# Transformer layer with two gated attention branches and top-k key selection

A Trainium2 kernel in Tile, and a series of changes to it. Each change is traced through the code, then its result is given.

The kernel projects a normalised sequence of 528 positions, scores keys with 16 index heads, masks all but the top 132 keys per query, runs two sets of eight attention heads, and gates, mixes and projects the result. Weights arrive by DMA in `raw` tiles; the scalar and vector engines split them into `hi` and `lo` parts, and the tensor engine adds three products of those parts in PSUM. A queue of `Unit` objects runs this ahead: `advance` splits the next unit and bounds the one behind it while the current one is multiplied. Attention work waits as closures in `pending` and is stepped between projections. Pools are opened and closed in phases over the same bytes, and Tile places every semaphore from the recorded accesses.

## The inputs

The reference program's inputs, by name, type and shape:

~~~text
x: float32 [1, 512, 2048]
meta_tokens: float32 [16, 2048]
rel_bias: float32 [32, 16]
pre_norm_w: float32 [1, 2048]
w_in: float32 [1, 2048, 11600]
kv_norm_w: float32 [1, 256]
w_uk: float32 [1, 256, 8, 128]
w_uv: float32 [1, 256, 8, 128]
idx_k_norm_w: float32 [1, 64]
idx_k_norm_b: float32 [1, 64]
diff_lambda: float32 [1, 4, 64]
diff_subln_w: float32 [1, 128]
w_o_a: float32 [1, 1024, 2048]
w_o_b: float32 [1, 1024, 2048]
w_out: float32 [1, 2048, 2048]
post_norm_w: float32 [1, 2048]
~~~

## The kernel

This version passes the check below. Parts that the changes do not touch are left out, as marked.

~~~python
from contextlib import ExitStack
import numpy as np
import concourse.bass as bass
import concourse.tile as tile
from concourse import mybir
from concourse.masks import make_identity
from concourse import bass_isa
from concourse._compat import with_exitstack
F32 = mybir.dt.float32
F32R = mybir.dt.float32r
F16 = mybir.dt.float16
BF16 = mybir.dt.bfloat16
I32 = mybir.dt.int32
AF = mybir.ActivationFunctionType
ALU = mybir.AluOpType
AX = mybir.AxisListType
PSUM = bass.MemoryType.PSUM
P = 128
D = 2048
KT = D // P
NM = 16
SEQ = 512
T = NM + SEQ
TH = T // 2
NH = 8
NIH = 16
NB = SEQ // P
NKB = [NM + P * (b + 1) for b in range(NB)]
NLB = [max(n, 256) for n in NKB]
TOPK = min(256, T // 4)
EPS = 1e-6
LAM_INIT = 0.2
A_SCALE = 128.0 ** -0.5
B_SCALE = 0.125
IW_SCALE = 1.0 / 32.0
NF = 656
NEG = -1.0e30
TAKEN = -3.4e38
DENIED = -1.0e38
PAD = -2.0e38
OFF_QA, OFF_CKV, OFF_ZA, OFF_IQ, OFF_IK = 0, 1024, 1280, 2304, 3328
OFF_QB, OFF_KB, OFF_VB, OFF_ZB, OFF_GA, OFF_GB = 3408, 4432, 5456, 6480, 7504, 9552
TILES = ([("ckv", j, OFF_CKV + P * j) for j in range(2)] + [("ik", 0, OFF_IK)]
# ... lines 44 to 50 left out
NFIRST = 5
EXP1 = 2.0 ** 23
SFIELD, UFIELD = 203.0, 51.0
MBUF = 10
NDIRECT = 4
OUT_ORDER = (1, 2, 6, 7, 5, 3, 4)
TIDX = {(n, j): i - NFIRST for i, (n, j, _) in enumerate(TILES)}
def f32(ap):
    return ap.bitcast(F32)
@with_exitstack
def layer_kernel(ctx, tc, xt_d, xn_d, cols_d, w0_d, wi_d, wkv_d, wo_d, wout_d, lam_d, post_d,
                 oh_d, rb_d, out_d):
    nc = tc.nc
    fscr = nc.dram_tensor("bias_by_distance", [NIH, NF], F32, kind="Internal")
    frep = nc.dram_tensor("bias_rows", [NIH, P, NF], F32, kind="Internal")
    HB = [P, 512]
    uscr = [nc.dram_tensor(f"u{k}_f32", HB, F32, kind="Internal").ap() for k in range(KT)]
    oscr = [nc.dram_tensor(f"o{i}_f32", HB, F32, kind="Internal").ap() for i in range(2 * NH)]
    gscr = [nc.dram_tensor(f"og{i}_f32", HB, F32, kind="Internal").ap() for i in range(2 * NH)]
    sscr = [[nc.dram_tensor(f"sg{a}_{c}", HB, F32, kind="Internal").ap() for c in range(KT)] for a in range(2)]
    tscr = [nc.dram_tensor(f"wout_t{i + 1}", [8, P, 1024], F32, kind="Internal").ap() for i in range(4)]
    msq = nc.dram_tensor("o_sumsq", [NH, 512], F32, kind="Internal").ap()
    rsq = nc.dram_tensor("o_rstd", [NH, 512], F32, kind="Internal").ap()
    const = ctx.enter_context(tc.tile_pool(name="const", bufs=1))
    wpool = ctx.enter_context(tc.tile_pool(name="wpool", bufs=2))
    opool = ctx.enter_context(tc.tile_pool(name="opool", bufs=1))
    upool = ctx.enter_context(tc.tile_pool(name="upool", bufs=1))
    ps = ctx.enter_context(tc.tile_pool(name="ps", bufs=4, space=PSUM))
    ident = const.tile([P, P], F32, name="ident")
    make_identity(nc, ident)
    ones = const.tile([P, P], F32, name="ones")
    nc.vector.memset(ones, 1.0)
    eps = const.tile([P, 1], F32, name="eps")
    nc.vector.memset(eps, EPS)
    cols = const.tile([P, 21], F32, name="cols")
    nc.scalar.dma_start(cols, cols_d)
    gsub = const.tile([P, 1], F32, name="gsub")
    nc.vector.tensor_scalar(gsub, cols[:, 20:21], 1.0 - LAM_INIT, None, op0=ALU.mult)
    pscale = const.tile([P, 2], F32, name="pscale")
    gs = const.tile([P, KT], F32, name="gs")
    uexp = const.tile([P, 2], F32, name="uexp")
    uH, uL = [None] * KT, [None] * KT
    def psum():
        return ps.tile([P, 512], F32, tag="a", name="acc")
    def squares(src, dst):
        junk = wpool.tile([P, 1024], BF16, tag="junk", name="junk", bufs=1)
# ... lines 97 to 103 left out
    def over_rows(ssq):
        r = wpool.tile([P, 16], F32, tag="rows", name="rows", bufs=4)[:, :ssq.shape[1]]
        nc.gpsimd.partition_all_reduce(r, ssq, P, bass_isa.ReduceOp.max)
        return r
    def power_of_two(r, exps):
        e = wpool.tile([P, 2], F32, tag="exp", name="exp", bufs=3)
# ... lines 110 to 114 left out
        sc = wpool.tile([P, 2], I32, tag="scale", name="scale", bufs=6)
# ... lines 116 to 119 left out
    def exps_with(dst, un, less=0.0):
        nc.vector.tensor_scalar(dst, un.bitcast(I32), (UFIELD - 127.0 - less) * EXP1, None, op0=ALU.add)
    def convert(src, shape, slots=None):
        raw = (wpool if slots is None else state["rawpool"]).tile(shape, F32, tag="raw", name="raw", bufs=4 if slots is None else 2)
# ... lines 124 to 126 left out
        hi = wpool.tile(shape, F32R, tag="hi", name="hi", bufs=2)
        nc.scalar.copy(hi, raw)
        lo = wpool.tile(shape, F32R, tag="lo", name="lo", bufs=2)
        nc.vector.tensor_sub(lo, raw, f32(hi))
        return hi, lo
    def split_parts(raw, slots):
        parts = [pool.tile([P, 512], F32R, tag=tag, name="wt") for pool, tag in slots]
        for i in range(2):
            nc.scalar.copy(parts[i], raw[:, i, :])
            nc.vector.tensor_sub(parts[2 + i], raw[:, i, :], f32(parts[i]))
        return parts[:2], parts[2:]
    def split16(hi, lo, src, s):
        nc.scalar.activation(hi, src, AF.Copy, scale=s)
        nc.vector.scalar_tensor_tensor(lo, src, s, hi, op0=ALU.mult, op1=ALU.subtract)
    def raw_tile():
        state["raws"] += 1
        if state["raws"] % 3 == 0 and "rawx" in state:
            return state["rawx"].tile([P, 8, P], F32, tag="rawx", name="raw", bufs=2)
        return wpool.tile([P, 8, P], F32, tag="raw", name="raw", bufs=4)
    class Unit:
        def __init__(self, n, j):
            self.key, self.raw = (n, j), []
            self.ssq = wpool.tile([P, 2], F32, tag="ssq", name="ssq", bufs=4)
            for hf in range(2):
                self.raw.append(raw_tile())
                nc.sync.dma_start(self.raw[-1], wi_d[TIDX[n, j], :, 8 * hf:8 * hf + 8, :])
        def bound(self, hf):
            squares(self.raw[hf], self.ssq[:, hf:hf + 1])
            if hf == 1:
                self.rows = over_rows(self.ssq)
        def scale(self):
            self.s, self.un = power_of_two(self.rows, uexp[:, 1:2] if self.key[0] == "qb" else uexp[:, 0:1])
            self.hi = wpool.tile([P, KT, P], F16, tag="hi", name="hi", bufs=2)
            self.lo = wpool.tile([P, KT, P], F16, tag="lo", name="lo", bufs=2)
        def split(self, hf):
            k = slice(8 * hf, 8 * hf + 8)
            split16(self.hi[:, k], self.lo[:, k], self.raw[hf], self.s)
    units = {"todo": [], "now": [], "use": None}
    def advance(hf):
        q = units["now"]
        if hf == 0:
            units["use"] = q.pop(0)
            if q:
                q[0].scale()
        if q:
            q[0].split(hf)
        if len(q) > 1:
            q[1].bound(hf)
        if hf == 0 and units["todo"]:
            q.append(Unit(*units["todo"].pop(0)))
        return units["use"]
    def first_units(todo):
        units["todo"] = list(todo)
        a = Unit(*units["todo"].pop(0))
        a.bound(0)
        a.bound(1)
        b = Unit(*units["todo"].pop(0))
        units["now"] = [a, b]
        a.scale()
        a.split(0)
        a.split(1)
        b.bound(0)
        b.bound(1)
    stream = [("iq", j, hf, wi_d[TIDX["iq", j], :, 8 * hf:8 * hf + 8, :], [P, 8, P])
              for j in range(2, 8) for hf in range(2)]
    wsrc = {1: wout_d[0, 0], 2: wout_d[1, 0], 3: wout_d[1, 1], 4: tscr[3], 5: tscr[0], 6: tscr[1], 7: tscr[2]}
    ystream = [("out", i, k, wsrc[i][k].rearrange("p (a b) -> p a b", a=2), [P, 2, 512])
                for i in OUT_ORDER for k in range(8)]
    state = {"raws": 0, "pos": 0, "ready": [], "stream": stream}
    def prefetch(n):
        q = state["stream"]
        while len(state["ready"]) < n and state["pos"] < len(q):
            e = q[state["pos"]]
            spare = state["spare"][e[2] % 2] if e[0] == "out" and e[2] % 4 >= 2 else None
            state["ready"].append((e[:3],) + convert(e[3], e[4], spare))
            state["pos"] += 1
    def weights(n, j, hf):
        prefetch(4 if n == "out" else 2)
        key, hi, lo = state["ready"].pop(0)
        assert key == (n, j, hf), (key, (n, j, hf))
        return hi, lo
    wt = {"next": 0, "loaded": []}
    def wt_load(pool, tags):
# ... lines 210 to 212 left out
        for tag, (ci, di) in zip(tags, ((0, 0), (0, 1), (1, 0), (1, 1))):
            t.append(pool.tile(HB, F32, tag=tag, name="wt"))
            d = nc.sync.dma_start(t[-1], wout_d[ci, di, k, :, 512 * n:512 * n + 512])
            tc.keep_in_program_order(d)
        wt["loaded"].append((k, n, t))
    def wt_sums():
        k, n, (b11, b12, b21, b22) = wt["loaded"].pop(0)
        for i, (o, x, y) in ((0, (b11, b12, b11)), (2, (b12, b22, b12)), (1, (b22, b22, b11)), (3, (b21, b21, b22))):
            nc.vector.tensor_sub(o, x, y)
            nc.scalar.dma_start(tscr[i][k, :, 512 * n:512 * n + 512], o)
    def mm3(out, aH, aL, bH, bL, start, stop):
        nc.tensor.matmul(out, aH, bH, start=start, stop=False)
        nc.tensor.matmul(out, aH, bL, start=False, stop=False)
        nc.tensor.matmul(out, aL, bH, start=False, stop=stop)
# ... lines 227 to 255 left out
    def rstd_cols(dst, ssq, n):
        nc.scalar.activation(dst, ssq, AF.Sqrt, bias=eps, scale=1.0 / n)
        nc.vector.reciprocal(dst, dst)
    attn = ExitStack()
    lgs = ExitStack()
    lgp = lgs.enter_context(tc.tile_pool(name="lgp", bufs=2, space=PSUM))
    keep = attn.enter_context(tc.tile_pool(name="keep", bufs=1))
    SC = [keep.tile([P, NKB[b]], F32, name=f"sc{b}") for b in range(NB)]
    ckH = [keep.tile([P, T], F32R, name=f"ckh{r}") for r in range(2)]
    ckL = [keep.tile([P, T], F32R, name=f"ckl{r}") for r in range(2)]
    IKH = keep.tile([P, T], F32R, name="ikh")
    IKL = keep.tile([P, T], F32R, name="ikl")
    iwn = keep.tile([P, NB, NIH], F32, name="iwn")
    def lgt():
        return lgp.tile([P, 2, 512], F32, tag="lg", name="lg")
    def halves(lg):
        return lg[:, :, :TH]
    def split2(ap):
        return ap.rearrange("p (a b) -> p a b", a=2)
    xg = ExitStack()
    xp32 = xg.enter_context(tc.tile_pool(name="xp32", bufs=1, reuse_waits="tile"))
    xH = [xp32.tile([P, T], F32R, name=f"xh{k}") for k in range(KT)]
    xL = [xp32.tile([P, T], F32R, name=f"xl{k}") for k in range(KT)]
    prep = ExitStack()
    pp = prep.enter_context(tc.tile_pool(name="prep", bufs=1, reuse_waits="tile"))
    xT = [opool.tile([P, T], F32, tag=f"o{k}", name=f"x{k}") for k in range(KT)]
    def first_weights(kp, c0, c1):
        raw = wpool.tile([P, 2, 3 * P], F32, tag="raw", name="raw3", bufs=4)[:, :, :c1 - c0]
        hi = wpool.tile([P, 2, 3 * P], F32R, tag="hi", name="hi3", bufs=2)[:, :, :c1 - c0]
        lo = wpool.tile([P, 2, 3 * P], F32R, tag="lo", name="lo3", bufs=2)[:, :, :c1 - c0]
        for s in (slice(0, 1), slice(1, 2)) if kp == 0 and c0 == 0 else (slice(0, 2),):
            nc.sync.dma_start(raw[:, s], w0_d[:, 2 * kp + s.start:2 * kp + s.stop, c0:c1])
            nc.scalar.copy(hi[:, s], raw[:, s])
            nc.vector.tensor_sub(lo[:, s], raw[:, s], f32(hi[:, s]))
        return hi, lo
    m8p = keep.tile([P, 8], F32, name="m8p")
    nc.vector.memset(m8p, 0.0)
    def wide_f32(k, name):
        return upool.tile([P, T], F32, tag=f"u{k}", name=name)
# ... lines 295 to 298 left out
    rstd = xp32.tile([P, T], F32, name="rstd")
# ... lines 300 to 302 left out
    for kp in range(KT // 2):
# ... lines 304 to 315 left out
        for k in range(max(0, 3 * kp - 1), min(KT, 3 * kp + 2)):
            if k < 2:
                nc.scalar.activation(sacc[k], xT[k], AF.Square)
            else:
                sq = pp.tile([P, T], F32, tag="sq", name="sq", bufs=3)
# ... lines 321 to 341 left out
    for r in range(2):
        c = wide_f32(12 + r, "ckv")
        nc.vector.tensor_mul(split2(c), halves(pc[r]), split2(rstd))
        ckv.append(c)
    nat = pp.tile([P, NB + 1, P], F32, name="nat")
    ikn = nat[:, :, :64]
    st = pp.tile([P, NB + 1], F32, name="st")
    stb = st.unsqueeze(2).to_broadcast([P, NB + 1, 64])
    sqc = pp.tile([P, T], F32, tag="sq", name="sqc", bufs=3)
    sqd = pp.tile([P, T], F32, tag="sq", name="sqd", bufs=3)
# ... lines 352 to 393 left out
    def bias_rows():
# ... lines 395 to 401 left out
        fsb = pp.tile([NIH, NF], F32, name="fsb")
        nc.vector.tensor_copy(split2(fsb), pf[:NIH, :, :NF // 2])
        nc.scalar.dma_start(fscr.ap(), fsb)
    def u_scale():
        g2 = pp.tile([P, KT], F32, name="g2")
        gsum = pp.tile([P, 1], F32, name="gsum")
# ... lines 408 to 413 left out
    def normalise(k):
        (nc.vector if k % 5 == 0 else nc.gpsimd).tensor_mul(xT[k], xT[k], rstd)
        nc.scalar.dma_start(uscr[k], xT[k][:, NM:T])
        u = upool.tile([P, 2, T], F16, tag=f"u{k}", name=f"u{k}")
        uH[k], uL[k] = u[:, 0], u[:, 1]
        split16(uH[k], uL[k], xT[k], gs[:, k:k + 1])
    piq = [psum(), psum()]
    nxt = [first_weights(kp, 3 * P, 5 * P) for kp in range(2)]
    for kp in range(KT // 2):
        hi, lo = nxt.pop(0)
        if kp + 2 < KT // 2:
            nxt.append(first_weights(kp + 2, 3 * P, 5 * P))
        for k in (2 * kp, 2 * kp + 1):
            for j in range(2):
# ... lines 428 to 440 left out
    ldot = pp.tile([P, 2], F32, name="ldot")
# ... lines 442 to 446 left out
    nlam = pp.tile([P, 1], F32, name="nlam")
# ... lines 448 to 450 left out
    nc.vector.tensor_copy(pscale[:, 1:2], nlam)
    prep.close()
    def stack64(psrc, scale, qpool, tag, bufs):
        q1 = qpool.tile([P, 512], F32R, tag=tag, name="q1", bufs=bufs)
        q2 = qpool.tile([P, 512], F32R, tag=tag, name="q2", bufs=bufs)
        a, b = (scale, scale) if isinstance(scale, float) else (scale[:64], scale[64:])
        nc.scalar.activation(q1[:64], psrc[:64], AF.Copy, scale=a)
        nc.scalar.activation(q2[64:], psrc[64:], AF.Copy, scale=b)
        nc.vector.scalar_tensor_tensor(q1[64:], psrc[:64], a, f32(q1[:64]),
                                       op0=ALU.mult, op1=ALU.subtract)
        nc.vector.scalar_tensor_tensor(q2[:64], psrc[64:], b, f32(q2[64:]),
                                       op0=ALU.mult, op1=ALU.subtract)
        return q1, q2
    def mm2(out, st_, mH, mL):
        nc.tensor.matmul(out, st_, mH, start=True, stop=False)
        nc.tensor.matmul(out, st_, mL, start=False, stop=True)
    idx = ExitStack()
    ip = idx.enter_context(tc.tile_pool(name="idx", bufs=1, reuse_waits="tile"))
    def scores(q, h):
        lg = lgt()
        for b in (0, 1):
            mm2(lg[:, b, :NLB[b]], q[:, b * P:(b + 1) * P], IKH[:, :NLB[b]], IKL[:, :NLB[b]])
        lg2 = lgt()
        mm2(lg2[:, 0, :NLB[2]], q[:, 2 * P:3 * P], IKH[:, :NLB[2]], IKL[:, :NLB[2]])
        srcs = [lg[:, 0, :NKB[0]], lg[:, 1, :NKB[1]], lg2[:, 0, :NKB[2]]]
        lg3 = lgt()
        for t in range(2):
            s = slice(TH * t, TH * t + TH)
            mm2(lg3[:, t, :TH], q[:, 3 * P:], IKH[:, s], IKL[:, s])
        srcs.append(halves(lg3))
        for b in range(NB):
            r = ip.tile([P, T], F32, tag="relu", name="relu", bufs=3)
            rv = r[:, :NKB[b]]
            nc.scalar.activation(split2(rv) if b == 3 else rv, srcs[b], AF.Relu)
            w = iwn[:, b, h:h + 1]
            if h == 0:
                nc.vector.tensor_scalar(SC[b], rv, w, None, op0=ALU.mult)
            else:
                nc.vector.scalar_tensor_tensor(SC[b], rv, w, SC[b], op0=ALU.mult, op1=ALU.add)
    BIAS_ORDER = list(range(NH, NIH)) + list(range(NH))
    pend = []
    NORMAL, KN = [2, 1, 2, 1, 2, 1, 2, 1, 1, 1, 1, 1], list(range(KT))
    for j in range(8):
        if j < 2:
            acc = piq[j]
        else:
            for acc in proj_iq(j):
                for _ in range(NORMAL.pop(0)):
                    normalise(KN.pop(0))
                scores(*pend.pop(0))
            if j == 6:
                first_units([(n, h) for h in range(NH) for n in ("qb", "kb", "vb")]
                            + [("qa", h) for h in range(NH)] + [("za", h) for h in range(NDIRECT)])
            for h in BIAS_ORDER[:3] if j < 7 else BIAS_ORDER:
                nc.sync.dma_start(frep.ap()[h], bass.AP(tensor=fscr, offset=h * NF, ap=[[0, P], [1, NF]]))
            del BIAS_ORDER[:3]
        q1, q2 = stack64(acc, 1.0, ip, "qs", 6)
        pend += [(q1, 2 * j), (q2, 2 * j + 1)]
    for p_ in pend:
        scores(*p_)
    idx.close()
    xg.close()
    lgs.close()
    rawx = ExitStack()
    state["rawx"] = rawx.enter_context(tc.tile_pool(name="rawx", bufs=1, reuse_waits="tile", side="right"))
    units["now"].append(Unit(*units["todo"].pop(0)))
    lg1 = attn.enter_context(tc.tile_pool(name="lg1", bufs=4, reuse_waits="tile", space=PSUM))
    def bank1():
        return lg1.tile([P, 512], F32, tag="s", name="s")
    ap_ = attn.enter_context(tc.tile_pool(name="attn", bufs=1, reuse_waits="tile"))
    def topk_ops():
        for b in range(NB):
            n = NKB[b]
            yield lambda b=b, n=n: nc.vector.memset(SC[b][:64, n - 64:n], DENIED)
            full, rest = divmod(TOPK, 8)
            for r in range(full + (rest > 0)):
                def rnd(b=b, r=r):
                    m8 = ap_.tile([P, 8], F32, tag="mx", name="m8", bufs=MXB)
                    nc.vector.max(m8, SC[b])
                    if r == full:
                        nc.vector.tensor_copy(m8p[:, :rest], m8[:, :rest])
                        m8 = m8p
                    nc.vector.match_replace(SC[b], m8, SC[b], TAKEN)
                yield rnd
            yield lambda b=b: nc.vector.tensor_scalar(SC[b], SC[b], -3.0e38, NEG, op0=ALU.is_gt, op1=ALU.mult)
    nc.vector.memset(m8p, PAD)
    topk = topk_ops()
    MXB = 3
    TK = [4, 3, 3, 3, 3, 3] + [2, 1, 2, 1, 2, 1] * 6 + [1, 1, 1, 0, 0, 0]
    def run_topk(n):
        for _ in range(n):
            f = next(topk, None)
            if f is None:
                return
            f()
    PH = ap_.tile([P, 11, P], F32R, name="PH")
    PL = ap_.tile([P, 11, P], F32R, name="PL")
    MS = ap_.tile([80, 512], F32R, name="MS")
    VS = [ap_.tile([80, P], F32R, name=f"VS{i}") for i in range(4)]
    for z_ in (PH[:, 0, :], PL[:, 0, :], MS, *VS):
        nc.gpsimd.memset(f32(z_), 0.0)
    KT_SLOTS = [slice(2, 6), slice(6, 9), slice(9, 11), slice(0, 2)]
    def put_meta(vs, src):
        nc.scalar.copy(vs[:NM], src)
        nc.scalar.copy(vs[32:32 + NM], src)
        nc.vector.tensor_sub(vs[64:64 + NM], src, f32(vs[:NM]))
    def bias_tile(h):
        g = ap_.tile([P, T], F32, tag="G", name="G", bufs=2)
        nc.sync.dma_start(g, bass.AP(tensor=frep, offset=h * P * NF + P - 1, ap=[[NF - 1, P], [1, T]]))
        nc.gpsimd.memset(g[:64, T - 64:T], NEG)
        return g
# ... lines 562 to 574 left out
    def p_tiles():
        return [ap_.tile([P, NKB[b]], F32, tag=f"pr{b}", name=f"pr{b}") for b in range(NB)]
    def pv_steps(pr, VH, VL, VM, done):
        def tpose(out, b, s):
            nc.tensor.transpose(out, pr[b][:, s], ident)
# ... lines 580 to 599 left out
        def pv():
            o = psum()
            nc.tensor.matmul(o, VM(), MS, start=True, stop=False)
            for kt in range(4):
                s = KT_SLOTS[kt]
                mm3(o[:, min(kt, 2) * P:], VH(kt), VL(kt), PH[:, s, :].rearrange("p a b -> p (a b)"),
                    PL[:, s, :].rearrange("p a b -> p (a b)"), False, kt == 3)
            done(o)
        return [tr, pv]
    def b_attend(h, q, kk, vt):
# ... lines 610 to 613 left out
        def vprep():
# ... lines 615 to 618 left out
            vh = ap_.tile([P, 4, P], F32R, tag="v", name="vh", bufs=4)
            vl = ap_.tile([P, 4, P], F32R, tag="v", name="vl", bufs=4)
# ... lines 621 to 625 left out
        def blk(b):
            mx = ap_.tile([P, 8], F32, tag="mx", name="mx", bufs=MXB)
            z = ap_.tile([P, 2], F32, tag="z", name="z", bufs=3)
            n = NKB[b]
            gb = g[:, T - n:T]
            dst = [pr[b], ap_.tile([P, T], F32, tag="p2", name="p2", bufs=4)[:, :n]]
            for m, qm in ((0, q1), (1, q2)):
                qs = qm[:, b * P:(b + 1) * P]
                src = []
                for s in [slice(0, NLB[b])] if b < 3 else [slice(0, TH), slice(TH, T)]:
                    lg = bank1()
                    mm2(lg[:, :s.stop - s.start], qs, kk[m][0][:, s], kk[m][1][:, s])
                    src.append(lg[:, :n if b < 3 else TH])
                softmax(src, gb, dst[m], mx[:, 2 * m:2 * m + 2], z[:, m:m + 1])
            nc.vector.reciprocal(z, z)
# ... lines 641 to 643 left out
        def done(o):
            ob = opool.tile(HB, F32, tag=f"o{h % 2}", name="ob")
            nc.scalar.copy(ob, o)
            nc.sync.dma_start(oscr[NH + h], ob)
            sq = opool.tile(HB, F32, tag=f"o{2 + h % 2}", name="sqo")
# ... lines 649 to 651 left out
            row = opool.tile(HB, F32, tag=f"o{4 + h % 2}", name="row")
            nc.scalar.copy(row[:1], pm[:1])
            nc.sync.dma_start(msq[h:h + 1], row[:1])
        def vsel(key):
            return lambda kt: Vn[key][:, kt, :]
        return ([vprep] + [lambda b=b: blk(b) for b in range(NB)]
                + pv_steps(pr, vsel("h"), vsel("l"), lambda: VS[h % 4], done))
    def kstack(acc, un):
        out = [[ap_.tile([P, T], F32R, tag="kk", name=n, bufs=6) for n in ("kh", "kl")] for _ in range(2)]
# ... lines 661 to 671 left out
    def small_weights(j):
        for i, n in enumerate(("wuk", "wuv")):
            raw = ap_.tile([P, 2, 256], F32, tag="raw2", name="raw2", bufs=2)
            nc.sync.dma_start(raw, wkv_d[j, :, i])
            hi, lo = [ap_.tile([P, 2, 256], F32R, tag=n + x, name=n + x) for x in "hl"]
            nc.scalar.copy(hi, raw)
            nc.vector.tensor_sub(lo, raw, f32(hi))
            small[n, j] = hi, lo
    def a_keys(j):
        hi, lo = small.pop(("wuk", j))
        ks = []
        for i in range(2):
            kh = ap_.tile([P, T], F32R, tag="kk", name="kah", bufs=6)
            kl = ap_.tile([P, T], F32R, tag="kk", name="kal", bufs=6)
            for t in range(2):
# ... lines 687 to 692 left out
                nc.vector.tensor_sub(kl[:, s], acc[:, :TH], f32(kh[:, s]))
            ks.append((kh, kl))
        return ks
    def a_values(j):
        hi, lo = small.pop(("wuv", j))
        vs = [[ap_.tile([P, 4, P], F32R, tag="v", name="va", bufs=4) for _ in range(2)] for _ in range(2)]
        for kt in range(5):
# ... lines 700 to 713 left out
    def a_attend(h, q, kk, v):
# ... lines 715 to 718 left out
        def blk(b):
            mx = ap_.tile([P, 8], F32, tag="mx", name="mx", bufs=MXB)
            n = NKB[b]
            gm = ap_.tile([P, T], F32, tag="p2", name="gm", bufs=4)
# ... lines 723 to 726 left out
            for s in [slice(0, NLB[b])] if b < 3 else [slice(0, TH), slice(TH, T)]:
                lg = bank1()
                mm3(lg[:, :s.stop - s.start], qh[:, qs], ql[:, qs], kh[:, s], kl[:, s], True, True)
                src.append(lg[:, :n if b < 3 else TH])
            z = mx[:, 2:3]
            softmax(src, gm[:, :n], e, mx[:, 0:2], z)
            nc.vector.reciprocal(z, z)
            nc.scalar.activation(e, e, AF.Copy, scale=z)
        def done(o):
            ob = opool.tile(HB, F32, tag=f"o{h % 2}", name="ob")
            nc.scalar.copy(ob, o)
            nc.sync.dma_start(oscr[h], ob)
# ... lines 739 to 742 left out
    def step(n=1):
        for _ in range(n):
            if pending:
                pending.pop(0)()
    for h in range(NH):
        for acc, un in proj_q("qb", h):
            step(2 if len(pending) == 7 else 1)
            run_topk(TK.pop(0))
        q = stack64(acc, un, ap_, "q", 4)
        for i in range(2 if h else 0):
            wt_load(opool, [f"o{6 + 4 * ((h + i) % 2) + x}" for x in range(4)])
        for acc, un in proj_kv("kb", h):
            step()
            run_topk(TK.pop(0))
        kk = kstack(acc, un)
        if h == NH - 1:
# ... lines 759 to 761 left out
        for acc, un in proj_kv("vb", h):
            step()
            run_topk(TK.pop(0))
        vt = ap_.tile([P, T], F32, tag="vt", name="vt", bufs=1)
        for t in range(2):
# ... lines 767 to 769 left out
    TS = {}
    def t_prep(k, ua, ub, t0, t1):
# ... lines 772 to 780 left out
        for i, t in ((0, t0), (2, t1)):
            hl = opool.tile([P, 2, 512], F16, tag=f"o{2 * k + i // 2}", name="tu")
# ... lines 783 to 786 left out
    def t_stage(k):
        o = [opool.tile(HB, F32, tag=f"o{x}", name="ts") for x in ([], [14, 15], [12, 13, 14, 15])[(k < 7) + (k < 6)]]
        return o + [ap_.tile([P, T], F32, tag="p2", name="ts", bufs=4)[:, :512] for _ in range(4 - len(o))]
    run_topk(1000)
    for h in range(NH):
# ... lines 792 to 796 left out
        una = wpool.tile([P, 1], F32, tag="una", name="una", bufs=2)
        nc.vector.tensor_scalar(una, un, A_SCALE, None, op0=ALU.mult)
        qh = ap_.tile([P, 512], F32R, tag="q", name="qh", bufs=4)
        ql = ap_.tile([P, 512], F32R, tag="q", name="ql", bufs=4)
# ... lines 801 to 806 left out
        pending = a_attend(h, (qh, ql), ks[h % 2], vs[h % 2])
        if h < NH - 1:
            t_prep(h + 1, *t_stage(h + 1))
    step(len(pending) - 2)
    early = []
    for h in range(2):
        for acc, un in proj_q("za", h):
            step()
        early.append((acc, un))
    attn.close()
    ps2 = ctx.enter_context(tc.tile_pool(name="ps2", bufs=4, reuse_waits="tile", space=PSUM))
    FACT = {1: ("A11", "B11"), 2: ("A12", "B21"), 3: ("S4", "B22"), 4: ("A22", "T4"),
            5: ("S1", "T1"), 6: ("S2", "T2"), 7: ("S3", "T3")}
    cnt = {"bank": 0, "conv": 0}
    def bank():
        pp_, tag = ((ps2, "b"), (ps, "a"))[cnt["bank"] % 2]
        cnt["bank"] += 1
        return pp_.tile([P, 512], F32, tag=tag, name="acc")
    class Pair:
        CHAIN = {1: "x", 6: "x", 7: "x", 4: "x", 5: "z", 3: "z", 2: "y"}
        def __init__(self, pool, load, con):
            self.pool, self.load, self.con = pool, load, con
            self.w, self.v, self.bank = {}, {}, {}
        def fetch(self):
            self.r = self.load()
            self.ssq = wpool.tile([P, 4], F32, tag="ssq4", name="ssq", bufs=3)
        def bound(self, x):
            squares(self.r[QUADS[x]], self.ssq[:, x:x + 1])
            if x == 3:
                self.rows = over_rows(self.ssq)
        def scale(self):
            self.s, self.un = power_of_two(self.rows, uexp[:, 0:1])
        def q(self, nm):
            self.v[nm] = self.pool().tile([P, 256], F32, tag="q", name=f"q{nm}", bufs=5)
            return self.v[nm]
        def mm(self, i):
            c = self.CHAIN[i]
            if c not in self.bank:
                self.bank[c] = bank()[:, :256]
                first = True
            else:
                first = False
            acc = self.bank[c]
            hi, lo = self.w[FACT[i][0]]
            for k in range(8):
                bH, bL = u_opnd(FACT[i][1], k)
                last = k == 7 and i in (4, 3, 2)
                for x, (a, b) in enumerate(((hi, bH), (hi, bL), (lo, bH))):
                    nc.tensor.matmul(acc, a[:, k, :], b, start=first and k == 0 and x == 0,
                                     stop=last and x == 2, skip_group_check=True)
            v = self.v
            if i in (1, 5, 6):
                nc.scalar.copy(self.q(i), acc)
            elif i == 2:
                self.con.tiles()
                nc.vector.tensor_add(self.con.r[0][:, :256], acc, v[1])
            elif i == 7:
                nc.vector.tensor_add(self.con.r[1][:, 256:], acc, v[5])
            elif i == 3:
                nc.vector.tensor_add(self.con.r[0][:, 256:], acc, v[6])
                r = self.con.r[0]
                nc.scalar.activation(r, r, self.con.func, scale=self.un)
                self.con.end(0)
            elif i == 4:
                r = self.con.r[1]
                nc.scalar.activation(r[:, 256:], r[:, 256:], self.con.func, scale=self.un)
                nc.scalar.activation(r[:, :256], acc, self.con.func, scale=self.un)
                self.con.end(1)
    QUADS = ("A11", "A21", "A12", "A22")
    FIRST, ORDER = (1, 2, 5, 6, 3, 7), (1, 5, 0, 6, 2, 3, 7)
    class Run:
        def __init__(self, pairs, ahead=3):
            self.pairs, self.ahead = pairs, ahead
            self.todo = [(0, i) for i in FIRST]
            for x in range(1, len(pairs)):
                self.todo += [(x, i) if i else (x - 1, 4) for i in ORDER]
            self.todo.append((len(pairs) - 1, 4))
            self.begin = {x: self.todo.index((x, 1)) for x in range(len(pairs))}
            self.at = {}
            for x in range(len(pairs)):
                b = self.begin[x]
                if x >= 2:
                    self.at.setdefault(self.begin[x - 1] - 2, []).append(pairs[x].fetch)
                if x >= 1:
                    for y in range(4):
                        self.at.setdefault(b - 8 + y, []).append(lambda x=x, y=y: pairs[x].bound(y))
                    self.at.setdefault(b - 4, []).append(pairs[x].scale)
        def prep(self, n):
            if n < len(self.todo):
                PREP[self.todo[n][1]](self.pairs[self.todo[n][0]])
        def run(self, hooks=None):
            for n in range(-2, 0):
                for f in self.at.get(n, ()):
                    f()
            for n, (x, i) in enumerate(self.todo):
                for f in self.at.get(n, ()):
                    f()
                self.prep(n + self.ahead)
                for f in (hooks or {}).get(n - len(self.todo), ()):
                    f()
                self.pairs[x].mm(i)
    ogpool = ctx.enter_context(tc.tile_pool(name="ogpool", bufs=1, reuse_waits="tile"))
    zg = ExitStack()
    zp = zg.enter_context(tc.tile_pool(name="zp", bufs=1, reuse_waits="tile"))
    def wide(nm, bufs=5):
        return zp.tile(HB, F32, tag="r", name=nm, bufs=bufs)
    rv = zp.tile([P, 32], F32, name="rv")
    nc.sync.dma_start(rv, msq.rearrange("h (a b) -> (h a) b", b=32))
    rstd_cols(rv, rv, P)
    nc.sync.dma_start(rsq.rearrange("h (a b) -> (h a) b", b=32), rv)
    def load_o(i):
        o = wide("o")
        nc.sync.dma_start(o, oscr[i])
        if i >= NH:
# ... lines 921 to 925 left out
    ogq = zp.tile([P, 2 * NH], F32, name="ogq")
    def gate_o(i, o, sz):
        if i < NH:
            nc.vector.tensor_mul(sz, sz, o)
        else:
            nc.vector.scalar_tensor_tensor(sz, o, gsub, sz, op0=ALU.mult, op1=ALU.mult)
        squares(sz, ogq[:, i:i + 1])
        nc.sync.dma_start(gscr[i], sz)
    def u_opnd(bn, k):
        if bn[0] == "T":
            return TS[bn, k]
        kk, c = {"B11": (k, 0), "B21": (k + 8, 0), "B22": (k + 8, 256)}[bn]
        return uH[kk][:, NM + c:NM + c + 256], uL[kk][:, NM + c:NM + c + 256]
    def direct(nm):
        def prep(pr):
            pr.w[nm] = [zp.tile([P, 8, P], F16, tag=x, name=x, bufs=5) for x in ("wh", "wl")]
            split16(*pr.w[nm], pr.r[nm], pr.s)
        return prep
    def summed(nm, eng, x, op, y, tag):
        def prep(pr):
            t = zp.tile([P, 8, P], F32, tag=tag, name=nm)
            eng.tensor_tensor(t, pr.r[x], pr.r[y], op)
            pr.r[nm] = t
        return prep
    def chain(*fs):
        def prep(pr):
            for f in fs:
                f(pr)
        return prep
    PREP = {1: direct("A11"), 2: direct("A12"), 4: direct("A22"),
            5: chain(summed("S1", nc.vector, "A21", ALU.add, "A22", "s1"), direct("S1")),
# ... lines 957 to 959 left out
    def u_loader(n, c0):
        def load():
            r = {}
            for nm, c, hf in (("A11", c0, 0), ("A21", c0 + 1, 0), ("A12", c0, 1), ("A22", c0 + 1, 1)):
                r[nm] = zp.tile([P, 8, P], F32, tag="a22", name="raw", bufs=3) if nm == "A22" else \
                    raw_tile()
                nc.sync.dma_start(r[nm], wi_d[TIDX[n, c], :, 8 * hf:8 * hf + 8, :])
            return r
        return load
    class Gate:
        def __init__(self, func, end, begin=None):
            self.func, self.begin, self.end = func, begin, lambda x: end(x, self)
        def tiles(self):
            self.r = wide("r0"), wide("r1")
            if self.begin is not None:
                self.o = self.begin()
    pairs = []
    for i in list(range(NDIRECT, NH, 2)) + list(range(NH, 2 * NH, 2)):
        def end(x, d, i=i):
            gate_o(i + x, d.o[x], d.r[x])
        n, c0 = ("za", i) if i < NH else ("zb", i - NH)
        pairs.append(Pair(lambda: zp, u_loader(n, c0), Gate(AF.Silu, end, lambda i=i: [load_o(i), load_o(i + 1)])))
    for c in range(0, KT, 2):
        for ab, n in enumerate(("ga", "gb")):
            def end(x, d, c=c, ab=ab):
                nc.scalar.dma_start(sscr[ab][c + x], d.r[x])
            pairs.append(Pair(lambda: zp, u_loader(n, c), Gate(AF.Sigmoid, end)))
    zg_run = Run(pairs)
    def gate_direct(h):
        o = load_o(h)
        sz = wide("sz")
        nc.scalar.activation(sz, early[h][0], AF.Silu, scale=early[h][1])
        gate_o(h, o, sz)
    t_prep(0, *[wide("ts") for _ in range(4)])
    for h in range(2, NDIRECT):
        for hf, (acc, un) in enumerate(proj_q("za", h)):
# ... lines 996 to 998 left out
            elif hf == 0:
                for y in range(4):
                    pairs[0].bound(y)
            else:
                pairs[0].scale()
                for n in range(zg_run.ahead):
                    zg_run.prep(n)
        early.append((acc, un))
    for h in range(2, NDIRECT):
        gate_direct(h)
    uk = [(upool, f"u{k}") for k in range(KT)]
    op = [(opool, f"o{k}") for k in range(KT)]
    ogs = [(ogpool, f"og{k}") for k in range(KT)]
    OG, OGS = {}, {}
    def og_scale():
        for ab in range(2):
            s, un = power_of_two(over_rows(ogq[:, ab * NH:ab * NH + NH]), UFIELD * EXP1)
            keep2 = const.tile([P, 2], F32, name=f"ogscale{ab}")
            nc.vector.tensor_copy(keep2[:, 0:1], s)
            exps_with(keep2[:, 1:2], un)
            OGS[ab] = keep2
    def early_og(x0, x1):
        for x in range(x0, x1, 2):
            g = zp.tile([P, 2, 512], F32, tag="a22", name="og2", bufs=3)
            for y in range(2):
                i = x + y
                nc.sync.dma_start(g[:, y], gscr[i])
                hl = ogs[i][0].tile([P, 2, 512], F16, tag=ogs[i][1], name="og")
                split16(hl[:, 0], hl[:, 1], g[:, y], OGS[i // NH][:, 0:1])
                OG[i] = (hl[:, 0], hl[:, 1])
    wo_todo = [(c, ab) for c in range(KT) for ab in range(2)]
    wo_now = []
    def wo_load():
        if wo_todo:
            c, ab = wo_todo.pop(0)
            raw = wpool.tile([P, 8, P], F32, tag="raw", name="raw", bufs=4)
            nc.sync.dma_start(raw, wo_d[ab, c])
            ssq = wpool.tile([P, 2], F32, tag="ssq", name="ssq", bufs=4)[:, :1]
            wo_now.append([(c, ab), raw, ssq, None])
    def wo_bound(x):
        if len(wo_now) > x:
            squares(wo_now[x][1], wo_now[x][2])
            wo_now[x][2] = over_rows(wo_now[x][2])
    def wo_split(x):
        if len(wo_now) > x:
            (c, ab), raw, ssq, _ = wo_now[x]
            s, un = power_of_two(ssq, OGS[ab][:, 1:2])
            hl = [wpool.tile([P, 8, P], F16, tag=x, name=x, bufs=2) for x in ("hi", "lo")]
            split16(*hl, raw, s)
            wo_now[x][3] = hl + [un]
    def wo_start():
        for _ in range(3):
            wo_load()
        wo_bound(0)
        wo_bound(1)
        wo_split(0)
    zg_run.run(hooks={-30: [og_scale], -5: [lambda: early_og(0, 8)], -3: [wo_start, lambda: early_og(8, 16)]})
    zg.close()
    rawx.close()
    xpool = ctx.enter_context(tc.tile_pool(name="xpool", bufs=1, reuse_waits="tile"))
    mp = ctx.enter_context(tc.tile_pool(name="mp", bufs=1, reuse_waits="tile"))
    xp = [(xpool, f"x{k}") for k in range(KT)]
    yg = ExitStack()
    yp = yg.enter_context(tc.tile_pool(name="yp", bufs=1, reuse_waits="tile"))
    def load_sg(c):
        t = []
        for ab in range(2):
            t.append(yp.tile(HB, F32, tag="sg", name="sg", bufs=6))
            nc.sync.dma_start(t[ab], sscr[ab][c])
        return t
    mixf = [None] * KT
    SM = {}
    MO = {}
    mtodo = [(i, k) for i in OUT_ORDER for k in range(8)]
    def mix_sums(k):
        lo, hi = mixf[k], mixf[k + 8]
        a11, a21, a12, a22 = lo[:, :256], lo[:, 256:], hi[:, :256], hi[:, 256:]
        sa, sb = [e[0].tile([P, 512], F32, tag=e[1], name="sm") for e in (xp[k], xp[8 + k])]
# ... lines 1077 to 1083 left out
    def mix_prep(n):
        for _ in range(min(n, len(mtodo))):
            i, k = mtodo.pop(0)
            x = mixf[k][:, :256] if i == 1 else SM[i, k]
            m = mp.tile([P, 2, 256], F32R, tag="m", name="m", bufs=MBUF)
            nc.scalar.copy(m[:, 0], x)
            nc.vector.tensor_sub(m[:, 1], x, f32(m[:, 0]))
            MO[i, k] = m
    sgs = [load_sg(0), load_sg(1)]
    for c in range(KT):
        sg = sgs.pop(0)
        if c + 2 < KT:
            sgs.append(load_sg(c + 2))
        if c in (3, 6):
            wt_load(yp, [f"w{x}" for x in range(4)])
        for ab in range(2):
            key, _, _, (hi, lo, un) = wo_now.pop(0)
            assert key == (c, ab)
            wo_load()
            wo_split(0)
            wo_bound(1)
            if not wo_now:
                state.update(pos=0, ready=[], stream=ystream)
                prefetch(1)
            acc = bank()
            for k in range(NH):
                mm3(acc, hi[:, k, :], lo[:, k, :], *OG[ab * NH + k], k == 0, k == NH - 1)
            nc.vector.scalar_tensor_tensor(sg[ab], acc, un, sg[ab], op0=ALU.mult, op1=ALU.mult)
        mixf[c] = uk[c][0].tile([P, 512], F32, tag=uk[c][1], name="mix")
        nc.vector.tensor_add(mixf[c], sg[0], sg[1])
        if c in (4, 7):
            wt_sums()
        if c >= 8:
            mix_sums(c - 8)
        if c >= 12:
            mix_prep(2)
    yg.close()
    fin = ctx.enter_context(tc.tile_pool(name="fin", bufs=1, reuse_waits="tile"))
    post = fin.tile([P, D], F32, name="post")
    state["spare"], state["rawpool"] = [ogs[8:12], ogs[12:]], fin
    ss = fin.tile([P, NB, 4], F32, name="ss")
    rs = fin.tile([P, NB], F32, name="rs")
    xb = {}
    C = {}
    def f32_slot(e):
        return e[0].tile([P, 512], F32, tag=e[1], name="f")
    def load_x(b):
        e = xp[:8] if b < 2 else xp[8:]
        for n in range(4):
            xb[b, n] = f32_slot(e[4 * (b % 2) + n])
            nc.sync.dma_start(xb[b, n], xn_d[b * P:(b + 1) * P, n * 512:(n + 1) * 512])
    def square(c, b, n):
        junk = fin.tile([P, 512], F32, tag="junk", name="junk", bufs=1)
        nc.scalar.activation(junk, c, AF.Square, accum_out=ss[:, b, n:n + 1])
    def by_post(c, b, n):
        if (b, n) not in C:
            C[b, n] = f32_slot(op[4 * b + n])
        nc.vector.tensor_mul(C[b, n], c, post[:, n * 512:(n + 1) * 512])
    def done(c, b, n):
        square(c, b, n)
        by_post(c, b, n)
# ... lines 1145 to 1155 left out
    V = {}
    def last_two(i, t, b, n0, accs):
        c = []
        for n in range(2):
            v = V["u2" if i == 3 else "u3", t, n]
            nc.vector.tensor_add(v, accs[t][n], v)
            square(v, b, n0 + n)
            c.append(v)
        r = rs[:, b:b + 1]
        nc.vector.tensor_reduce(r, ss[:, b, :], AX.X, ALU.add)
# ... lines 1166 to 1201 left out
    for x, i in enumerate(OUT_ORDER):
        pool, tag = (ps, "a") if x % 2 else (ps2, "b")
        accs = [[pool.tile([P, 512], F32, tag=tag, name="acc") for _ in range(2)] for _ in range(2)]
        tail = 4 if i == OUT_ORDER[-1] else 0
# ... lines 1206 to 1223 left out
def _buckets():
    rel = np.arange(NF) - (T - 1)
    n = np.abs(rel)
    lim = np.array([8, 12, 16, 23, 32, 46, 64, 91])
    b = np.where(n < 8, n, 7 + (n[:, None] >= lim[None, :]).sum(1))
    return np.where(rel > 0, 16, 0) + b
_INS = ["xt", "xn", "cols", "w0", "wi", "wkv", "wo", "wout", "lam", "post", "oh", "rb"]
_OUTS = [((SEQ, D), "float32")]
def _layout(inp):
# ... lines 1233 to 1238 left out
    o["cols"] = np.concatenate([
        a["pre_norm_w"][0].reshape(KT, P).T,
        a["kv_norm_w"][0].reshape(2, P).T,
        np.tile(a["idx_k_norm_w"][0], 2)[:, None],
        np.tile(a["idx_k_norm_b"][0], 2)[:, None],
# ... lines 1244 to 1262 left out
def kernel(**inputs):
# ... lines 1264 to 1270 left out
    for name in _INS:
        arr = np.ascontiguousarray(laid[name])
        arrays[f"in_{name}_dram"] = arr
        args.append(nc.dram_tensor(f"in_{name}_dram", arr.shape, _mybir.dt.from_np(arr.dtype),
                                   kind="ExternalInput").ap())
    for i, (shape, dtype) in enumerate(_OUTS):
        dt = _mybir.dt.from_np(np.dtype(dtype))
        args.append(nc.dram_tensor(f"out_{i}_dram", shape, dt, kind="ExternalOutput").ap())
# ... lines 1279 to 1283 left out
~~~

## The check

Each version is built for the chip and then run in the instruction-level simulator with its race detector on. The run must end, and the outputs must be finite and agree with the reference within bounds. A version can fail by a data race (a PSUM bank conflict among them), a semaphore race, a deadlock, NaN or inf, wrong values, a read of memory that it has not written, or a refusal by the build. The simulator fills memory that was never written with NaN and refuses most reads of bytes that still belong to an earlier tile. Tile gives a tile its slot at its first write; tiles of one tag take their slots in the order in which the code first writes them, while other ready work may be reordered; a deadlock over slots is found when the kernel is built.

## Change 1, to the kernel above

~~~diff
--- before.py
+++ after.py
@@ -177,16 +177,13 @@
         return units["use"]
     def first_units(todo):
         units["todo"] = list(todo)
-        a = Unit(*units["todo"].pop(0))
-        a.bound(0)
-        a.bound(1)
-        b = Unit(*units["todo"].pop(0))
-        units["now"] = [a, b]
+        a, b, c = units["now"] = [Unit(*units["todo"].pop(0)) for _ in range(3)]
+        for u in (a, b):
+            u.bound(0)
+            u.bound(1)
         a.scale()
         a.split(0)
         a.split(1)
-        b.bound(0)
-        b.bound(1)
     stream = [("iq", j, hf, wi_d[TIDX["iq", j], :, 8 * hf:8 * hf + 8, :], [P, 8, P])
               for j in range(2, 8) for hf in range(2)]
     wsrc = {1: wout_d[0, 0], 2: wout_d[1, 0], 3: wout_d[1, 1], 4: tscr[3], 5: tscr[0], 6: tscr[1], 7: tscr[2]}
@@ -273,11 +270,11 @@
     def split2(ap):
         return ap.rearrange("p (a b) -> p a b", a=2)
     xg = ExitStack()
-    xp32 = xg.enter_context(tc.tile_pool(name="xp32", bufs=1, reuse_waits="tile"))
+    xp32 = xg.enter_context(tc.tile_pool(name="xp32", bufs=1))
     xH = [xp32.tile([P, T], F32R, name=f"xh{k}") for k in range(KT)]
     xL = [xp32.tile([P, T], F32R, name=f"xl{k}") for k in range(KT)]
     prep = ExitStack()
-    pp = prep.enter_context(tc.tile_pool(name="prep", bufs=1, reuse_waits="tile"))
+    pp = prep.enter_context(tc.tile_pool(name="prep", bufs=1))
     xT = [opool.tile([P, T], F32, tag=f"o{k}", name=f"x{k}") for k in range(KT)]
     def first_weights(kp, c0, c1):
         raw = wpool.tile([P, 2, 3 * P], F32, tag="raw", name="raw3", bufs=4)[:, :, :c1 - c0]
@@ -465,7 +462,7 @@
         nc.tensor.matmul(out, st_, mH, start=True, stop=False)
         nc.tensor.matmul(out, st_, mL, start=False, stop=True)
     idx = ExitStack()
-    ip = idx.enter_context(tc.tile_pool(name="idx", bufs=1, reuse_waits="tile"))
+    ip = idx.enter_context(tc.tile_pool(name="idx", bufs=1))
     def scores(q, h):
         lg = lgt()
         for b in (0, 1):
@@ -512,12 +509,11 @@
     xg.close()
     lgs.close()
     rawx = ExitStack()
-    state["rawx"] = rawx.enter_context(tc.tile_pool(name="rawx", bufs=1, reuse_waits="tile", side="right"))
-    units["now"].append(Unit(*units["todo"].pop(0)))
-    lg1 = attn.enter_context(tc.tile_pool(name="lg1", bufs=4, reuse_waits="tile", space=PSUM))
+    state["rawx"] = rawx.enter_context(tc.tile_pool(name="rawx", bufs=1, side="right"))
+    lg1 = attn.enter_context(tc.tile_pool(name="lg1", bufs=4, space=PSUM))
     def bank1():
         return lg1.tile([P, 512], F32, tag="s", name="s")
-    ap_ = attn.enter_context(tc.tile_pool(name="attn", bufs=1, reuse_waits="tile"))
+    ap_ = attn.enter_context(tc.tile_pool(name="attn", bufs=1))
     def topk_ops():
         for b in range(NB):
             n = NKB[b]
@@ -814,7 +810,7 @@
             step()
         early.append((acc, un))
     attn.close()
-    ps2 = ctx.enter_context(tc.tile_pool(name="ps2", bufs=4, reuse_waits="tile", space=PSUM))
+    ps2 = ctx.enter_context(tc.tile_pool(name="ps2", bufs=4, space=PSUM))
     FACT = {1: ("A11", "B11"), 2: ("A12", "B21"), 3: ("S4", "B22"), 4: ("A22", "T4"),
             5: ("S1", "T1"), 6: ("S2", "T2"), 7: ("S3", "T3")}
     cnt = {"bank": 0, "conv": 0}
@@ -905,9 +901,9 @@
                 for f in (hooks or {}).get(n - len(self.todo), ()):
                     f()
                 self.pairs[x].mm(i)
-    ogpool = ctx.enter_context(tc.tile_pool(name="ogpool", bufs=1, reuse_waits="tile"))
+    ogpool = ctx.enter_context(tc.tile_pool(name="ogpool", bufs=1))
     zg = ExitStack()
-    zp = zg.enter_context(tc.tile_pool(name="zp", bufs=1, reuse_waits="tile"))
+    zp = zg.enter_context(tc.tile_pool(name="zp", bufs=1))
     def wide(nm, bufs=5):
         return zp.tile(HB, F32, tag="r", name=nm, bufs=bufs)
     rv = zp.tile([P, 32], F32, name="rv")
@@ -1055,11 +1051,11 @@
     zg_run.run(hooks={-30: [og_scale], -5: [lambda: early_og(0, 8)], -3: [wo_start, lambda: early_og(8, 16)]})
     zg.close()
     rawx.close()
-    xpool = ctx.enter_context(tc.tile_pool(name="xpool", bufs=1, reuse_waits="tile"))
-    mp = ctx.enter_context(tc.tile_pool(name="mp", bufs=1, reuse_waits="tile"))
+    xpool = ctx.enter_context(tc.tile_pool(name="xpool", bufs=1))
+    mp = ctx.enter_context(tc.tile_pool(name="mp", bufs=1))
     xp = [(xpool, f"x{k}") for k in range(KT)]
     yg = ExitStack()
-    yp = yg.enter_context(tc.tile_pool(name="yp", bufs=1, reuse_waits="tile"))
+    yp = yg.enter_context(tc.tile_pool(name="yp", bufs=1))
     def load_sg(c):
         t = []
         for ab in range(2):
@@ -1118,7 +1114,7 @@
         if c >= 12:
             mix_prep(2)
     yg.close()
-    fin = ctx.enter_context(tc.tile_pool(name="fin", bufs=1, reuse_waits="tile"))
+    fin = ctx.enter_context(tc.tile_pool(name="fin", bufs=1))
     post = fin.tile([P, D], F32, name="post")
     state["spare"], state["rawpool"] = [ogs[8:12], ogs[12:]], fin
     ss = fin.tile([P, NB, 4], F32, name="ss")
~~~

The change drops `reuse_waits="tile"` from every pool that has it, and moves the third `Unit` from after `rawx` opens into `first_units`, which issues three units' loads before any bounds or splits. Two things are to be checked: whether every tile of a reopened pool is written only after the earlier pool's readers finish, and whether the four `raw` slots suffice until `proj_iq(7)` has its weights.

The last accesses to a closed pool's tiles stand above its close: `scores(*p_)` before `idx.close()`, the `step()` calls before `attn.close()`, the loop over `c` before `yg.close()`. Tile makes a tile's release depend on all its accessors, and a new tile at those bytes waits for it. This place holds.

`first_units` runs at `j == 6`, before `state["rawx"]` exists, so `raw_tile` sends six loads to tag `raw` of `wpool`, with four slots. `a` and `b` take two each; `a.split(0)` and `a.split(1)` free `a`'s pair, and `c` takes it. `b` and `c` now hold all four.

`prefetch(2)` keeps two entries ready, so `convert` for `("iq", 7, 1)` runs in the `weights` call that takes `("iq", 7, 0)`. Its `raw` needs `b`'s splits, made by `advance` after that loop. They first write `b`'s `hi`, which follows `convert`'s `hi` in that tag's order. `convert` fills its `hi` by `nc.scalar.copy(hi, raw)` from the tile still waiting. The circle is `raw`, `b`'s split, `convert`'s `hi`, `raw`: a deadlock.

Verdict: it deadlocks.

Result: the version deadlocked.

~~~text
DeadlockException: Deadlock detected!
Tile raw_1575 (needed by I-1576, InstDMACopy from kernel.py::124) is waiting for a slot of tag 'raw' (without tag= or offset=, a tile's tag is its name) of pool 'wpool' (bufs=4); all of that tag's slots are held by raw_1532, raw_1534, raw_1537, raw_1539.
If the tiles on a line above must be live at the same time, raise bufs= for their tag or give some of them another tag.
  line 1275, in kernel: with _tile.TileContext(nc) as tc:
~~~

## Change 2, to the kernel above

~~~diff
--- before.py
+++ after.py
@@ -512,12 +512,12 @@
     xg.close()
     lgs.close()
     rawx = ExitStack()
-    state["rawx"] = rawx.enter_context(tc.tile_pool(name="rawx", bufs=1, reuse_waits="tile", side="right"))
+    state["rawx"] = rawx.enter_context(tc.tile_pool(name="rawx", bufs=1, side="right"))
     units["now"].append(Unit(*units["todo"].pop(0)))
-    lg1 = attn.enter_context(tc.tile_pool(name="lg1", bufs=4, reuse_waits="tile", space=PSUM))
+    lg1 = attn.enter_context(tc.tile_pool(name="lg1", bufs=4, space=PSUM))
     def bank1():
         return lg1.tile([P, 512], F32, tag="s", name="s")
-    ap_ = attn.enter_context(tc.tile_pool(name="attn", bufs=1, reuse_waits="tile"))
+    ap_ = attn.enter_context(tc.tile_pool(name="attn", bufs=1))
     def topk_ops():
         for b in range(NB):
             n = NKB[b]
~~~

The change drops `reuse_waits="tile"` from `rawx`, `lg1` and `ap_`, the pools opened once `idx`, `xg` and `lgs` are closed. Two things are to be checked: whether the appended `Unit`'s load into `rawx` can start without waiting on work queued behind it, and whether `lg1` and `ap_` tiles are first written only after the last reads of `lgp`, `ip` and `xp32` tiles at those bytes.

`raw_tile` has counted four tiles in `first_units`, so the appended `Unit` draws numbers 5 and 6. Number 5 goes to tag `raw` of `wpool`: `b` holds two of four slots, `a`'s two were freed by its splits, `convert` for `("iq", 7, 1)` takes one and number 5 the other. Number 6, divisible by 3, goes to `rawx`, over closed pools. Their users come earlier: `NORMAL` sums to 16, so every `normalise` precedes `xg.close()`; of 16 `scores` calls, twelve run in the loop and four in `for p_ in pend`, before `idx.close()`. Their `relu`, `qs` and `lg` slots are freed by reads inside `scores`. The load waits only on earlier work.

`lgp` has two tiles of two banks and `ps` four of one; the Trainium skill's PSUM page counts eight banks, so `lg1`'s four tiles lie on `lgp`'s. `bank1` is defined after `lgs.close()`, and the first `ap_` writes shown are the `nc.gpsimd.memset` calls on `PH` and its companions. Tile releases a tile after all its accessors, here instructions above the closes, and those first writes wait for the releases.

Verdict: it passes the check.

Result: the version passed the check.

## Change 3, on top of change 2

~~~diff
--- before.py
+++ after.py
@@ -273,11 +273,11 @@
     def split2(ap):
         return ap.rearrange("p (a b) -> p a b", a=2)
     xg = ExitStack()
-    xp32 = xg.enter_context(tc.tile_pool(name="xp32", bufs=1, reuse_waits="tile"))
+    xp32 = xg.enter_context(tc.tile_pool(name="xp32", bufs=1))
     xH = [xp32.tile([P, T], F32R, name=f"xh{k}") for k in range(KT)]
     xL = [xp32.tile([P, T], F32R, name=f"xl{k}") for k in range(KT)]
     prep = ExitStack()
-    pp = prep.enter_context(tc.tile_pool(name="prep", bufs=1, reuse_waits="tile"))
+    pp = prep.enter_context(tc.tile_pool(name="prep", bufs=1))
     xT = [opool.tile([P, T], F32, tag=f"o{k}", name=f"x{k}") for k in range(KT)]
     def first_weights(kp, c0, c1):
         raw = wpool.tile([P, 2, 3 * P], F32, tag="raw", name="raw3", bufs=4)[:, :, :c1 - c0]
@@ -465,7 +465,7 @@
         nc.tensor.matmul(out, st_, mH, start=True, stop=False)
         nc.tensor.matmul(out, st_, mL, start=False, stop=True)
     idx = ExitStack()
-    ip = idx.enter_context(tc.tile_pool(name="idx", bufs=1, reuse_waits="tile"))
+    ip = idx.enter_context(tc.tile_pool(name="idx", bufs=1))
     def scores(q, h):
         lg = lgt()
         for b in (0, 1):
@@ -513,7 +513,6 @@
     lgs.close()
     rawx = ExitStack()
     state["rawx"] = rawx.enter_context(tc.tile_pool(name="rawx", bufs=1, side="right"))
-    units["now"].append(Unit(*units["todo"].pop(0)))
     lg1 = attn.enter_context(tc.tile_pool(name="lg1", bufs=4, space=PSUM))
     def bank1():
         return lg1.tile([P, 512], F32, tag="s", name="s")
@@ -814,7 +813,7 @@
             step()
         early.append((acc, un))
     attn.close()
-    ps2 = ctx.enter_context(tc.tile_pool(name="ps2", bufs=4, reuse_waits="tile", space=PSUM))
+    ps2 = ctx.enter_context(tc.tile_pool(name="ps2", bufs=4, space=PSUM))
     FACT = {1: ("A11", "B11"), 2: ("A12", "B21"), 3: ("S4", "B22"), 4: ("A22", "T4"),
             5: ("S1", "T1"), 6: ("S2", "T2"), 7: ("S3", "T3")}
     cnt = {"bank": 0, "conv": 0}
@@ -905,9 +904,9 @@
                 for f in (hooks or {}).get(n - len(self.todo), ()):
                     f()
                 self.pairs[x].mm(i)
-    ogpool = ctx.enter_context(tc.tile_pool(name="ogpool", bufs=1, reuse_waits="tile"))
+    ogpool = ctx.enter_context(tc.tile_pool(name="ogpool", bufs=1))
     zg = ExitStack()
-    zp = zg.enter_context(tc.tile_pool(name="zp", bufs=1, reuse_waits="tile"))
+    zp = zg.enter_context(tc.tile_pool(name="zp", bufs=1))
     def wide(nm, bufs=5):
         return zp.tile(HB, F32, tag="r", name=nm, bufs=bufs)
     rv = zp.tile([P, 32], F32, name="rv")
@@ -1055,11 +1054,11 @@
     zg_run.run(hooks={-30: [og_scale], -5: [lambda: early_og(0, 8)], -3: [wo_start, lambda: early_og(8, 16)]})
     zg.close()
     rawx.close()
-    xpool = ctx.enter_context(tc.tile_pool(name="xpool", bufs=1, reuse_waits="tile"))
-    mp = ctx.enter_context(tc.tile_pool(name="mp", bufs=1, reuse_waits="tile"))
+    xpool = ctx.enter_context(tc.tile_pool(name="xpool", bufs=1))
+    mp = ctx.enter_context(tc.tile_pool(name="mp", bufs=1))
     xp = [(xpool, f"x{k}") for k in range(KT)]
     yg = ExitStack()
-    yp = yg.enter_context(tc.tile_pool(name="yp", bufs=1, reuse_waits="tile"))
+    yp = yg.enter_context(tc.tile_pool(name="yp", bufs=1))
     def load_sg(c):
         t = []
         for ab in range(2):
@@ -1118,7 +1117,7 @@
         if c >= 12:
             mix_prep(2)
     yg.close()
-    fin = ctx.enter_context(tc.tile_pool(name="fin", bufs=1, reuse_waits="tile"))
+    fin = ctx.enter_context(tc.tile_pool(name="fin", bufs=1))
     post = fin.tile([P, D], F32, name="post")
     state["spare"], state["rawpool"] = [ogs[8:12], ogs[12:]], fin
     ss = fin.tile([P, NB, 4], F32, name="ss")
~~~

The change drops `reuse_waits="tile"` from the remaining pools and removes the line that appends a third `Unit` to `units["now"]` after `rawx` opens. Two things are to be checked: whether pools such as `zp` and `fin` write reused bytes only after their earlier readers finish, and whether `advance` still calls both `bound(0)` and `bound(1)` on each `Unit` before `over_rows` reads its `ssq`.

`zg.close()` follows `zg_run.run`, and `fin` opens after `yg.close()`, behind the loop over `c` that adds every `load_sg` pair and sums both `wt_load` sets, loaded at 3 and 6 and summed at 4 and 7. Tile releases each tile after all its accessors, and a new tile at those bytes waits. This place holds.

`first_units` leaves `units["now"] = [a, b]`, each with both bounds done. The first `advance(0)` pops `a`, so `q` is `[b]`; `b.scale()` and `b.split(0)` run. `if len(q) > 1` is false, so nothing is bounded, and only then does `q.append` add the third unit, `("vb", 0)`.

`advance(1)` splits `b` and finds two entries, so it calls `bound(1)` on the third. That passes `self.ssq[:, 1:2]` to `squares`, and `over_rows(self.ssq)` then gives both columns to `partition_all_reduce`. Column 0 belongs to a `bound(0)` that was never called for this unit. The simulator meets a read of unwritten bytes in `ssq`; on a chip the maximum would include stale bytes and omit half 0.

Verdict: it reads memory that it has not written, or goes out of bounds.

Result: the version read memory that it had not written, or went out of bounds.

~~~text
RuntimeError: Attempt to read data for sbuf tensor ssq_1829 (id: 314) accessed memory that's partially uninitialized
~~~

## Change 4, on top of change 2

~~~diff
--- before.py
+++ after.py
@@ -177,11 +177,10 @@
         return units["use"]
     def first_units(todo):
         units["todo"] = list(todo)
-        a = Unit(*units["todo"].pop(0))
-        a.bound(0)
-        a.bound(1)
-        b = Unit(*units["todo"].pop(0))
-        units["now"] = [a, b]
+        a, b, c = units["now"] = [Unit(*units["todo"].pop(0)) for _ in range(3)]
+        for u in (a, b):
+            u.bound(0)
+            u.bound(1)
         a.scale()
         a.split(0)
         a.split(1)
@@ -273,11 +272,11 @@
     def split2(ap):
         return ap.rearrange("p (a b) -> p a b", a=2)
     xg = ExitStack()
-    xp32 = xg.enter_context(tc.tile_pool(name="xp32", bufs=1, reuse_waits="tile"))
+    xp32 = xg.enter_context(tc.tile_pool(name="xp32", bufs=1))
     xH = [xp32.tile([P, T], F32R, name=f"xh{k}") for k in range(KT)]
     xL = [xp32.tile([P, T], F32R, name=f"xl{k}") for k in range(KT)]
     prep = ExitStack()
-    pp = prep.enter_context(tc.tile_pool(name="prep", bufs=1, reuse_waits="tile"))
+    pp = prep.enter_context(tc.tile_pool(name="prep", bufs=1))
     xT = [opool.tile([P, T], F32, tag=f"o{k}", name=f"x{k}") for k in range(KT)]
     def first_weights(kp, c0, c1):
         raw = wpool.tile([P, 2, 3 * P], F32, tag="raw", name="raw3", bufs=4)[:, :, :c1 - c0]
@@ -465,7 +464,7 @@
         nc.tensor.matmul(out, st_, mH, start=True, stop=False)
         nc.tensor.matmul(out, st_, mL, start=False, stop=True)
     idx = ExitStack()
-    ip = idx.enter_context(tc.tile_pool(name="idx", bufs=1, reuse_waits="tile"))
+    ip = idx.enter_context(tc.tile_pool(name="idx", bufs=1))
     def scores(q, h):
         lg = lgt()
         for b in (0, 1):
@@ -814,7 +813,7 @@
             step()
         early.append((acc, un))
     attn.close()
-    ps2 = ctx.enter_context(tc.tile_pool(name="ps2", bufs=4, reuse_waits="tile", space=PSUM))
+    ps2 = ctx.enter_context(tc.tile_pool(name="ps2", bufs=4, space=PSUM))
     FACT = {1: ("A11", "B11"), 2: ("A12", "B21"), 3: ("S4", "B22"), 4: ("A22", "T4"),
             5: ("S1", "T1"), 6: ("S2", "T2"), 7: ("S3", "T3")}
     cnt = {"bank": 0, "conv": 0}
@@ -905,9 +904,9 @@
                 for f in (hooks or {}).get(n - len(self.todo), ()):
                     f()
                 self.pairs[x].mm(i)
-    ogpool = ctx.enter_context(tc.tile_pool(name="ogpool", bufs=1, reuse_waits="tile"))
+    ogpool = ctx.enter_context(tc.tile_pool(name="ogpool", bufs=1))
     zg = ExitStack()
-    zp = zg.enter_context(tc.tile_pool(name="zp", bufs=1, reuse_waits="tile"))
+    zp = zg.enter_context(tc.tile_pool(name="zp", bufs=1))
     def wide(nm, bufs=5):
         return zp.tile(HB, F32, tag="r", name=nm, bufs=bufs)
     rv = zp.tile([P, 32], F32, name="rv")
@@ -1055,11 +1054,11 @@
     zg_run.run(hooks={-30: [og_scale], -5: [lambda: early_og(0, 8)], -3: [wo_start, lambda: early_og(8, 16)]})
     zg.close()
     rawx.close()
-    xpool = ctx.enter_context(tc.tile_pool(name="xpool", bufs=1, reuse_waits="tile"))
-    mp = ctx.enter_context(tc.tile_pool(name="mp", bufs=1, reuse_waits="tile"))
+    xpool = ctx.enter_context(tc.tile_pool(name="xpool", bufs=1))
+    mp = ctx.enter_context(tc.tile_pool(name="mp", bufs=1))
     xp = [(xpool, f"x{k}") for k in range(KT)]
     yg = ExitStack()
-    yp = yg.enter_context(tc.tile_pool(name="yp", bufs=1, reuse_waits="tile"))
+    yp = yg.enter_context(tc.tile_pool(name="yp", bufs=1))
     def load_sg(c):
         t = []
         for ab in range(2):
@@ -1118,7 +1117,7 @@
         if c >= 12:
             mix_prep(2)
     yg.close()
-    fin = ctx.enter_context(tc.tile_pool(name="fin", bufs=1, reuse_waits="tile"))
+    fin = ctx.enter_context(tc.tile_pool(name="fin", bufs=1))
     post = fin.tile([P, D], F32, name="post")
     state["spare"], state["rawpool"] = [ogs[8:12], ogs[12:]], fin
     ss = fin.tile([P, NB, 4], F32, name="ss")
~~~

The change drops `reuse_waits="tile"` from the remaining pools and makes `first_units` create three units up front and bound two, keeping its later `b.bound` calls and the later append. Two things are to be checked: whether the `raw` and `hi` slots held by queued units can be freed without work that waits for them, and whether reopened pools write bytes only after their earlier readers finish.

`first_units` makes three units at `j == 6`, before `rawx` opens, so six loads go to tag `raw` of `wpool`, with four slots. `a` and `b` fill them, `a`'s two splits free a pair, and `c` takes it: `b` and `c` hold four. The second pair of `b.bound` calls rewrites `b`'s own `ssq` and replaces its `rows`, and takes no `raw` or `hi` slot.

Because `prefetch(2)` keeps two entries, the `weights` call for `("iq", 7, 0)` makes `convert` load `("iq", 7, 1)`. Its `raw` finds no slot and needs `b.split`, which `advance` issues only once the `j` loop is over. Tag `hi` has two slots and is first written in code order: `a`, then `convert`'s `hi` for `("iq", 7, 1)`, then `b`. `convert`'s `hi` is copied from its waiting `raw`; `b`'s `hi` stands behind it; `b`'s `raw` slots stay held until that split. `c` is split later still. The circle closes.

For the reopened pools, the last accesses precede each `close()`, and Tile's releases depend on all accessors, so that order holds. The retained append lies behind the loop; the build deadlocks on `raw`.

Verdict: it deadlocks.

Result: the version deadlocked.

~~~text
DeadlockException: Deadlock detected!
Tile raw_1581 (needed by I-1582, InstDMACopy from kernel.py::124) is waiting for a slot of tag 'raw' (without tag= or offset=, a tile's tag is its name) of pool 'wpool' (bufs=4); all of that tag's slots are held by raw_1532, raw_1534, raw_1537, raw_1539.
If the tiles on a line above must be live at the same time, raise bufs= for their tag or give some of them another tag.
  line 1278, in kernel: with _tile.TileContext(nc) as tc:
~~~
